# A change to a kernel

A Trainium2 kernel in raw Bass. Each change is traced through the code before it is run; then its result is given, and at the end why.

## The inputs

From the reference program:

~~~python
D_MODEL = 1024
BATCH = 1
SEQ = 256
DEPTH = 2
MIX_WIDTH = D_MODEL
GDN_HEADS = 4
GDN_HEAD_DIM = 128
GDN_WIDTH = GDN_HEADS * GDN_HEAD_DIM
GDN_CONV = 4
GDN_CHUNK = 64
NSA_HEADS = 8
NSA_KV_HEADS = 2
NSA_HEAD_DIM = 64
NSA_WIDTH = NSA_HEADS * NSA_HEAD_DIM
NSA_KV_WIDTH = NSA_KV_HEADS * NSA_HEAD_DIM
CMP_LEN = 32
CMP_STRIDE = 16
CMP_HIDDEN = 2 * NSA_HEAD_DIM
SEL_BLOCK = 64
N_SELECT = 16
WINDOW = 512
Q_BLOCK = 128
ROPE_THETA = 500000.0
ROT_DIM = NSA_HEAD_DIM // 4
D_FF = 2816
N_ADA = 9
NORM_EPS = 1e-6
IN_SIZES = (3 * GDN_WIDTH, GDN_WIDTH, GDN_HEADS, GDN_HEADS,
            NSA_WIDTH, NSA_KV_WIDTH, NSA_KV_WIDTH, NSA_KV_WIDTH,
            NSA_KV_WIDTH, NSA_KV_WIDTH, NSA_KV_WIDTH, 3 * NSA_HEADS)
IN_WIDTH = sum(IN_SIZES)
N_MIXERS = 2
N_META = 16
BLOCK = 128
EPS = 1e-6
NEG_INF = -1e30
FOX_HEADS = 16
FOX_HEAD_DIM = D_MODEL // FOX_HEADS
FOX_IN = 3 * D_MODEL + FOX_HEADS
FOX_FORGET_BIAS = 2.0
HG_HEADS = 8
HG_KEY_DIM = 128
N_GROUPS = 4
TOP_K = 2
def setup_inputs(seed=0):
    out = dict(first_inputs(seed))
    for name, value in second_inputs(seed + 1).items():
        if name != "x":
            out[name + "_2"] = value
    return out
def setup_inputs(seed=0):
    import zlib
    import numpy as np
    out = dict(_drawn_inputs(seed))
    spreads = {}
    factors = {'norm_g': 2.789,
     'gdn_norm_g': 5.031,
     'cmp_pe_k': 4.696,
     'nsa_norm_g': 4.081,
     'fox_norm_2': 3.613,
     'fox_b_f_2': 2.75,
     'fox_q_norm_2': 4.021,
     'fox_k_norm_2': 7.068,
     'hg_norm_2': 3.996,
     'hg_b_f_2': 64.0,
     'hg_lb_logits_2': 2.976,
     'hg_o_norm_2': 14.468,
     'moe_b_grp_2': 23.765,
     'moe_b_rt_2': 16.221,
     'moe_norm_2': 6.003}
    for name, (base, spread) in spreads.items():
        noise = np.random.default_rng([zlib.crc32(name.encode()), seed]).standard_normal(out[name].shape)
        drawn = base * np.exp(spread * noise) if base else spread * noise
        out[name] = jnp.asarray(drawn.astype(out[name].dtype))
    for name, factor in factors.items():
        out[name] = (out[name] * factor).astype(out[name].dtype)
    return out
~~~

## The kernel

This version passes the check below. Parts that the changes do not touch are left out, as marked.

~~~python
from contextlib import ExitStack
import numpy as np
import concourse.bass as bass
from concourse import mybir
P = 128
D = 1024
KC = D // P
T1 = 256
META = 16
T2 = T1 + META
DEPTH = 2
NADA = 9 * D // P
# ... lines 13 to 19 left out
FOXH, FOXD = 16, 64
# ... lines 21 to 24 left out
RING = 8
COLS = 256
# ... lines 27 to 39 left out
    at, out = 0, {}
# ... lines 41 to 44 left out
CONST, NCONST = layout([("ident", P), ("ones", P), ("upper", P), ("negrow", T2), ("strict", P), ("blk64", P),
# ... lines 46 to 58 left out
ADA_PART = KC * 3 * P // COLS
# ... lines 60 to 62 left out
def ada_share(l, i, step):
    for at, layer, first in (((0, 0), 0, ADA_PART), ((0, 1), 1, 0), ((1, 0), 1, FFN_SHARE)):
        if (l, i) == at:
            past = lambda n: first + min(2 * n, n + FFN_SHARE - 10, FFN_SHARE)
# ... lines 67 to 75 left out
def slab_plan(stages):
    out = []
    for st in stages:
# ... lines 79 to 88 left out
        elif st[0] == "mix":
            for p, i in enumerate(MIX_ORDER):
                out += [("cmpw", st[1], s, "pe") for s in range(2)] if p == 8 else []
                out += [("mixin", st[1], i, "pe")] + [("ada", st[1], n, "dve") for n in mix_share(st[1], p)]
            out += [("mixout", st[1], s, "pe") for s in range(4)]
        elif st[0] == "fox":
            out += [("foxin", 4 * part + g, "pe") for g in range(4) for part in range(3)]
            out += [("foxout", s, "pe") for s in range(4)]
        elif st[0] == "hg":
# ... lines 98 to 105 left out
def nth_slab(st, slab, n):
    return slab + n + (sum(MIX_ADA[st[1]][:n]) if st[0] == "mix" else 0)
def slab_width(s):
    return KC * 32 if s[0] == "mixin" and s[2] == 13 else SLAB
HG_LAST = tuple(range(2, 18, 2)) + (29, 30, 31, 32, 26, 28, 34, 36)
# ... lines 111 to 117 stand in the diff
    return [(w[0], int(w[1:])) for w in FOX_FILL.get(n, ())]
def paired(plan, i):
    return plan[i][0] in ("eup", "edown") and plan[i + 1:i + 2] and plan[i + 1][0] in ("eup", "edown") and i % 2 == 0
# ... lines 121 to 128 left out
def releases(plan):
    count = dict(up_done=0, y_done=0, ada_rows=0, ada_acc=0, proj_done=0, xu=0, xd=0)
    out = []
    for s in plan:
# ... lines 133 to 144 left out
        elif s[0] == "hgin":
            out.append(("proj_done", count["proj_done"] + HG_LAST[s[1]]))
            count["proj_done"] += HG_LAST[-1] if s[1] == 15 else 0
# ... lines 148 to 153 left out
        else:
            name, n = "proj_done", slab_jobs(s)
        count[name] += n
# ... lines 157 to 163 stand in the diff
    out = []
    if st[0] == "mix":
        out += [("nq", c, c // 2, c % 2 * P, "act") for c in range(4)]
        out += [("nk", 0, 2, 0, "act"), ("vc", 0, 2, P, "act")]
        for i, slab in ((1, 3), (2, 4)):
# ... lines 169 to 178 left out
        out += [("half", c, 16 + c // 2, c % 2 * P, "dve") for c in range(KC)]
        out += [("out", c, 16 + c // 2, c % 2 * P, "dve") for c in range(KC)]
    elif st[0] == "fox":
# ... lines 182 to 187 stand in the diff
        value = lambda t: [("hv", (i, t), 8 + i, 0, "act") for i in range(4)]
        gate = lambda c0: [("hgate", c, 12 + c // 2, c % 2 * P, "act") for c in range(c0, c0 + 4)]
# ... lines 190 to 196 left out
    for st in stages:
# ... lines 198 to 204 left out
def x_written(stages):
    out, steps, jobs, dve_jobs, h = [("x_in", 32)], 0, 0, 0, 0
    for st in stages:
# ... lines 208 to 213 left out
        elif st[0] in ("mix", "fox", "hg"):
            dve_jobs += sum(j[4] == "dve" for j in stage_jobs(st))
            out.append(("proj_dve", dve_jobs))
# ... lines 217 to 225 left out
def slab_array(s, a):
    k = s[0]
    part = lambda w, i, at=0: rows(w[:, at + i * COLS:at + (i + 1) * COLS], KC)
    if k == "ada":
        return part(a["ada_w"][s[1]], s[2])
# ... lines 231 to 261 left out
    two = lambda v: np.concatenate([v, v]).reshape(P, 1)
# ... lines 263 to 332 left out
def build(nc, ap, stages, marks):
    plan = slab_plan(stages)
    free, arrive = releases(plan), arrivals(plan)
    with ExitStack() as ctx:
# ... lines 337 to 357 left out
        ps = ctx.enter_context(nc.psum_tensor("ps", [P, 8, 512], F32))
        col = lambda name, i=0, n=1: vec[:, VEC[name][0] + i:VEC[name][0] + i + n]
        cst = lambda name, i=0, n=P: const[:, CONST[name][0] + i:CONST[name][0] + i + n]
        ident, ones, upper = cst("ident"), cst("ones"), cst("upper")
        eps = cst("eps", 0, 1)
        def view(at, *shape, whole=arena):
            n = int(np.prod(shape))
            v = whole[:, at:at + n]
            if len(shape) == 1:
                return v
            names = "abcd"[:len(shape)]
            return v.rearrange(f"p ({' '.join(names)}) -> p {' '.join(names)}", **dict(zip(names, shape)))
# ... lines 370 to 417 left out
        def stepper(engine, l=None, path="sparse"):
            eng = {"pe": nc.tensor, "act": nc.scalar, "dve": nc.vector}[engine]
            name = (lambda e: e + "_step") if l is None else (lambda e: f"{path}_{e}{l}")
            def mark(ins, *key):
                marks.put(name(engine), key)
                ins.then_inc(s[name(engine)], 1)
            def await_(other, *key):
                eng.wait_ge(s[name(other)], marks.value(name(other), key))
# ... lines 426 to 428 left out
        bank = lambda i, n=512: ps[:, i, 0:n]
# ... lines 430 to 437 left out
        DECT, LL, QE, KBE, VB, KD, ZC, EC, K2, Z30 = (14600, 15624, 16648, 17672, 18696, 19720, 20744, 20808, 20872, 21384)
        HC, VCMP = 11108, 11172
# ... lines 440 to 446 stand in the diff
        job_at = [0]
        for st_ in stages:
# ... lines 449 to 453 left out
        mix_jobs = [j[0:2] for j in stage_jobs(("mix", 0))]
# ... lines 455 to 457 left out
        def shares_of(st):
            if st[0] == "ffn":
                return (FFN_STEPS - 1, FFN_SHARE) if ada_share(*st[1:], 0)[2] else (0, 0)
            if st[0] == "mix":
# ... lines 462 to 465 left out
        before = lambda q, e: sum(j[4] == e for j in jobs[:job_at[q]])
        act_before = lambda q: before(q, "act")
        dve_before = lambda q: before(q, "dve")
        FY = 17672
        fox_order = [KC * part + 2 * g + c for g in range(4) for part in range(2) for c in range(2)]
        fox_chunk = lambda d: view(FQ, 2 * KC, T2)[:, fox_order[d]]
        fox_job = lambda d: 7 * (d // 4) + d % 4
        def fox_bank7_reader(w):
            last = FOX_BANK7[FOX_BANK7.index(w) - 1] if w != "s0" else None
            return last and ("fln" if last[0] == "s" else "y_att", int(last[1:]))
        def attn_units(st):
            if st[0] == "fox":
                return [(0, i, 2 * g + c) for g in range(4) for i in range(3) for c in range(2)]
            return [(br, i, j) for br in (1, 2, 0) for i in range(2) for j in range(4)]
        def score_bank(st, n, e, keys):
            return ps[:, (2 if st[0] == "fox" else 4) + e, 0:keys]
        def turn_bank(st, e, a, b):
            return ps[:, 4 + e, a:b] if st[0] == "fox" else ps[:, 6, e * T1 + a:e * T1 + b]
        def value_bank(st, n, e):
            return ps[:, 6 if st[0] == "fox" else 7, 64 * e:64 * e + 64]
        def attn_operands(st, br, i, j):
            if st[0] == "fox":
                vals = view(FV, 3, D)
# ... lines 489 to 499 left out
        HQ, HB, HK, HG, HV = 0, 2176, 4352, 6528, 8704
        HSC, HE, HTMP, HQE, HKD, HKDT, HST, HO, HLB, HEB = (11776, 12800, 13824, 14848, 15872, 16896, 17920, 18944,
# ... lines 502 to 524 left out
        part = lambda at, *shape: view(at, *shape, whole=arena_parts)
        HI_W = 5 * T1
        HH_HI = HI_W + HI_RING * SLAB
        hh_hi, hh_lo = part(HH_HI, KC, T1), part(HH_HI + KC * T1, KC, T1)
        hid_hi, hid_lo = part(HH_HI + 2 * KC * T1, 2, 2, T1), part(HH_HI + (2 * KC + 4) * T1, 2, 2, T1)
        def hi_slab(i, k=KC):
            return part(HI_W + split_at[i] % HI_RING * SLAB, k, SLAB // k)
        def split_seq(q, st):
            return [i for i in split_slabs if slab_at[q] <= i < slab_at[q + 1]] if st[0] == "ffn" else []
        def norm_of(st):
            if st[0] == "ffn" or st[0] == "mix":
                l, i = st[1], (1 if st[0] == "mix" else 2 * st[2])
                m = lambda j: (lambda k: mod[:, l, (3 * i + j) * KC + k:(3 * i + j) * KC + k + 1])
                return T1, m(1), m(0)
            name, at = {"final": ("final_g", 0), "fox": ("fox_g", 0), "hg": ("hg_g", 0)}.get(st[0], ("moe_g", None))
# ... lines 540 to 543 left out
        def sum_slab(eng, steps, i, n):
# ... lines 545 to 547 left out
            wt = slab_view(i)
            for k in range(KC):
                if k == 0:
                    ins = nc.vector.tensor_scalar(acc[:, n % 4, :], wt[:, 0, :], cond[:, 0:1], None, ALU.mult)
                else:
                    ins = nc.vector.scalar_tensor_tensor(out=acc[:, n % 4, :], in0=wt[:, k, :], scalar=cond[:, k:k + 1],
# ... lines 554 to 560 left out
        def _(pe):
# ... lines 562 to 567 left out
            mark, await_ = stepper("pe")
            def run_jobs(q, st, lo, hi, slab, job, rhs=h, h_at=None, behind=False):
                n = T1 if st[0] == "mix" else T2
# ... lines 571 to 577 stand in the diff
                            if sl == 3:
                                pe.wait_ge(s["ada_col"], shares_before(q))
                            mix_cols(q, st, sl - 3 and sum(MIX_ADA[st[1]][:sl - 2]), sum(MIX_ADA[st[1]][:sl - 1]))
# ... lines 581 to 586 stand in the diff
                    if kind == "cmp":
                        wt = slab_view(nth_slab(st, slab, sl), 16)
                        await_("dve", q, "kp", idx)
                        for i2 in range(16):
                            mm = nc.tensor.matmul(ps[0:32, b, 0:P], kp[:, idx, i2 // 8, i2 % 8], wt[:, i2, :], start=(i2 == 0), stop=(i2 == 15))
# ... lines 592 to 597 stand in the diff
                        if idx < 2:
                            await_("dve", q, "vb", idx)
                        for k in range(4, KC):
                            mm = nc.tensor.matmul(bank(4 + idx % 2, n), wt[:, k, c0:c0 + P], rhs[:, k, 0:n],
                                                  start=(k == 4), stop=(k == KC - 1))
                    elif kind in ("vtok", "gba", "fv", "hv"):
                        t = idx if kind == "gba" else idx[1]
                        at, size = (KT1 if st[0] == "mix" else KT2)[t]
                        width = {"vtok": P, "gba": 32}.get(kind, COLS)
                        if kind == "gba":
                            wt = ring[:, nth_slab(st, slab, sl) % RING, 0:KC * 32].rearrange("p (k n) -> p k n", k=KC)
                        for k in range(KC):
# ... lines 610 to 621 stand in the diff
            def pe_l2(q, l, idx, b):
                if idx % 2 == 0:
                    await_("act", q, "sq", idx // 2)
# ... lines 625 to 630 left out
            def pe_gr(q, l, t, b):
                for i in range(GH):
                    g1 = view(SMALL + 96, 8)[:, GH * t + i:GH * t + i + 1]
                    mm = nc.tensor.matmul(ps[:, b, i * P:(i + 1) * P], g1.to_broadcast([P, P]), upper, start=True, stop=True)
                return mm
            def pe_gk(q, l, t, b):
                await_("dve", q, "unitn", 3)
                for i in range(GH):
                    mm = nc.tensor.transpose(ps[:, b, i * P:(i + 1) * P], view(QO, 12, T1)[:, 4 + i, t * P:(t + 1) * P], ident)
# ... lines 640 to 646 left out
            def pe_ct(q, l, idx, b):
                taken(pe, q, "cmp", 1)
                for c in range(2):
                    mm = nc.tensor.transpose(ps[:, b, c * 32:(c + 1) * 32], z30[0:32, c], ident[0:32, 0:32])
# ... lines 651 to 659 left out
            def gdn_values(q):
                await_("act", q, "qkv", 2)
                for t in range(2):
                    for i in range(GH):
                        mm = nc.tensor.transpose(ps[:, 4 + t, i * P:(i + 1) * P],
                                                 view(QO, 12, T1)[:, 8 + i, t * P:(t + 1) * P], ident)
                    mark(mm, q, "vtok", t)
            def gdn(q, l, st, slab, job):
                qo = view(QO, 12, T1)
                half = lambda a, b: run_jobs(q, st, 45 + a, 45 + b, slab, job)
# ... lines 670 to 774 left out
            def nsa_rope(q, l):
                nqk = view(NQK, 7, T1)
                for j in range(7):
                    mm = nc.tensor.matmul(ps[:, 4 + j // 2, j % 2 * T1:j % 2 * T1 + T1], cst("rope"), nqk[:, j],
# ... lines 779 to 781 left out
            def attention(q, st):
                units = attn_units(st)
                pb, pt = view(PB, 2, 2, T2), view(PT, 2, 2, 3 * P)
                def scores(n):
                    br, i, j = units[n]
                    qt, kk, vv, tiles, keys = attn_operands(st, br, i, j)
# ... lines 788 to 790 left out
                    if st[0] == "fox" and n % 6 == 0:
                        await_("dve", q, "fn", n // 6 * 4 + 3)
                    for e in range(2):
                        o = score_bank(st, n, e, keys)[0:qn]
                        fox = st[0] == "fox"
                        mm = nc.tensor.matmul(o, qt[64 * e:64 * e + 64, at:at + qn], kk[64 * e:64 * e + 64, 0:keys],
# ... lines 797 to 804 stand in the diff
                    _, _, vv, tiles, keys = attn_operands(st, br, i, j)
                    qn = tiles[i][1]
                    await_("act", q, "exp", n)
                    if n >= 1:
                        await_("act", q, "pt", n - 1)
                    for e in range(2):
                        for c, (k0, kn, _) in enumerate(vv[e]):
                            mm = nc.tensor.transpose(turn_bank(st, e, c * P, c * P + qn)[0:kn], pb[0:qn, n % 2, e, k0:k0 + kn],
                                                     ident[0:qn, 0:qn])
                    mark(mm, q, "turn", n)
                def values(n):
                    br, i, j = units[n]
                    _, _, vv, tiles, keys = attn_operands(st, br, i, j)
# ... lines 818 to 821 left out
                    if st[0] == "fox" and n % 6 == 0:
# ... lines 823 to 837 left out
            def turn_outputs(q, st):
                for i, (at, qn) in enumerate(KT1):
                    await_("dve", q, "o_ready", i)
                    for c in range(4):
                        mm = nc.tensor.transpose(ps[:, 6 + i, c * P:c * P + qn], nsa_out[0:qn, i, c * P:(c + 1) * P],
                                                 ident[0:qn, 0:qn])
                    mark(mm, q, "y_att", i)
# ... lines 845 to 880 left out
            def hg_scan(q, st, slab, job):
                sc, kd, kdt, stt = view(HSC, 8, P), view(HKD, 8, P), view(HKDT, 8, P), view(HST, 8, P)
                qeb, hv = view(HQE, 8, P), view(HV, 3, D)
# ... lines 884 to 951 left out
            def token_rows(q, g):
                half, t = divmod(g, 3)
# ... lines 954 to 980 left out
            def gather(q, half, mark_at, wait_at, banks):
                hi, lo, pm = part(HTOK, 3, D), part(HTLO, 3, D), part(PM, 3, SLOTS)
                for t in range(3):
                    wait_at("dve", q, "pm", half, t)
                for k in range(KC):
                    wait_at("dve", q, "lo", 2 + 3 * (k // 4))
                    if k >= 4:
                        wait_at("act", q, "xs", half, k - 4)
# ... lines 989 to 1002 left out
            def sparse_pe(q, l, slab):
# ... lines 1004 to 1006 left out
                def up_part(e, k):
# ... lines 1008 to 1013 left out
                    for c in range(4):
                        for hh in range(2):
                            wt = slab_view(slab + up_at(e, k, hh), 4)
# ... lines 1017 to 1026 left out
                def down_part(e):
# ... lines 1028 to 1030 left out
                    for hh in range(2):
                        slab_here(pe, slab + down_at(e, hh))
                        wt = slab_view(slab + down_at(e, hh), 2)
# ... lines 1034 to 1085 left out
            def dense_pe(q, l, slab):
                steps = 2 * NE
                mark2, await2 = stepper("pe", l, "dense")
                def up(k):
                    ex, hh = divmod(k, 2)
                    for f in range(2):
# ... lines 1092 to 1094 left out
                        for j, b in ((0, 0), (1, 2)):
                            for kk in range(2):
# ... lines 1097 to 1099 left out
                                wt = slab_view(i, 4)
# ... lines 1101 to 1108 left out
                def down(k):
                    ex, hh = divmod(k, 2)
                    i = slab + down_at(ex, hh)
                    wt = slab_view(i, 2)
# ... lines 1113 to 1174 left out
            def ada_rows(i, n, b):
# ... lines 1176 to 1178 left out
                wt = slab_view(i)
# ... lines 1180 to 1184 left out
            def ada_cols(n, j):
                pe.wait_ge(s["ada_acc"], n + 1)
                pick = cst("sel", 0, 1) if n < ADA_PART else ones[:, 0:1]
                for f in range(2):
                    mm = nc.tensor.matmul(ps[:, 7, 300 + 2 * j + f:301 + 2 * j + f], acc[:, n % 4, f * P:(f + 1) * P],
                                          pick, start=True, stop=True)
# ... lines 1191 to 1236 left out
            for q, st in enumerate(stages):
# ... lines 1238 to 1272 left out
                elif st[0] == "mix":
                    job = job_at[q]
                    run_jobs(q, st, 0, 14, slab, job, h_at=("h_ready", n_ready - KC))
# ... lines 1276 to 1283 left out
                    run_jobs(q, st, 14, 16, slab, job)
                    await_("dve", q, "roped", 3)
                    scores(0)
                    for n_unit in range(n_units):
                        for i in MIX_STEPS[n_unit]:
                            run_jobs(q, st, i, i + 1, slab, job)
# ... lines 1290 to 1296 left out
                    run_jobs(q, st, 53, 61, slab, job, behind=True)
                    slab += 20
                elif st[0] == "fox":
                    job = job_at[q]
                    run_jobs(q, st, 0, 4, slab, job, h_at=("h_mul", n_mul - KC))
                    fox_logits(q)
                    for d in range(3):
                        run_jobs(q, st, 4 + d, 5 + d, slab, job)
                        fox_sum(q, d)
                    fox_forget(q)
                    fox_sum(q, 3)
# ... lines 1308 to 1320 stand in the diff
                                fox_turn(q, i)
# ... lines 1322 to 1328 stand in the diff
                    run_jobs(q, st, 0, 16, slab, job, h_at=("h_mul", n_mul - KC))
                    hg_scan(q, st, slab, job)
                    await_("dve", q, "y_hg")
                    run_jobs(q, st, 36, 44, slab, job, behind=True)
# ... lines 1333 to 1337 left out
        def _(act):
# ... lines 1339 to 1354 left out
            def take(j):
                act.wait_ge(s["proj_done"], j + 1)
# ... lines 1357 to 1373 left out
            def mix_task(q, st, i):
                kind, idx, _, _, _ = stage_jobs(st)[i]
# ... lines 1376 to 1378 left out
                if kind in ("qkv", "z"):
                    act.wait_ge(s["proj_done"], j + 1)
                    dst = view(QI, 12, T1 + 3)[:, idx, 3:] if kind == "qkv" else view(ZS, 4, T1)[:, idx]
                    nc.scalar.copy(dst, bank(b, T1)).then_inc(s["proj_act"], 1)
                elif kind == "cmp":
                    act.wait_ge(s["proj_done"], j + 1)
                    nc.scalar.copy(z30[0:32, idx], ps[0:32, b, 0:P]).then_inc(s["proj_act"], 1)
                elif kind == "ct":
                    act.wait_ge(s["proj_done"], j + 1)
                    mark(nc.scalar.activation(view(EC, 64), ps[:, b, 0:64], ACT.Exp, scale=-1.0), q, "ec")
                    nc.scalar.copy(view(ZC, 64), ps[:, b, 0:64]).then_inc(s["proj_act"], 1)
                elif kind == "cw":
                    act.wait_ge(s["proj_done"], j + 1)
# ... lines 1392 to 1394 left out
                elif kind == "gr":
                    act.wait_ge(s["proj_done"], j + 1)
                    mark(nc.scalar.activation(view(QE, 8, P)[:, 4 * idx:4 * idx + 4],
                                              ps[:, b, :].rearrange("p (a n) -> p a n", a=4), ACT.Exp), q, "eg", idx)
                elif kind == "l2":
                    act.wait_ge(s["proj_done"], j + 1)
# ... lines 1401 to 1414 left out
            def gdn(q, l):
# ... lines 1416 to 1439 left out
                await_("dve", q, "zero")
# ... lines 1441 to 1481 left out
            def attention(q, st):
# ... lines 1483 to 1485 left out
                scale = 0.125 if st[0] == "mix" else 1.0
                def exp(n):
                    br, i, j = units[n]
                    tiles, keys = attn_operands(st, br, i, j)[3:]
# ... lines 1490 to 1496 left out
                def copy(n):
                    br, i, j = units[n]
                    _, _, vv, tiles, keys = attn_operands(st, br, i, j)
# ... lines 1500 to 1514 left out
            def nsa_root(q):
                for i in range(2):
                    r8 = nsa_rms[:, 8 * i:8 * i + 8]
                    await_("dve", q, "oss", i)
                    mark(nc.scalar.activation(r8, r8, ACT.Ln, scale=1.0 / 64, bias=eps), q, "orms0", i)
                    await_("act", q, "orms0", i)
                    mark(nc.scalar.activation(r8, r8, ACT.Exp, scale=-0.5), q, "orms", i)
            def take_outputs(q, st):
                for i, (at, qn) in enumerate(KT1):
                    await_("pe", q, "y_att", i)
                    src = ps[:, 6 + i, :].rearrange("p (a n) -> p a n", a=4)[:, :, 0:qn]
                    mark(nc.scalar.activation(h[:, 4:8, at:at + qn], src, ACT.Copy, scale=col("nsa_g", st[1])),
                         q, "y_att", i)
            def square(q, d):
                act.wait_ge(s["proj_dve"], dve_before(q) + d + 1)
# ... lines 1530 to 1532 left out
            def root(q, d):
                await_("pe", q, "fss", d)
                mark(nc.scalar.activation(sq[:, d % 8, :], bank(7, T2), ACT.Ln, scale=1.0 / FOXD, bias=eps), q, "fln", d)
                await_("act", q, "fln", d)
                mark(nc.scalar.activation(sq[:, d % 8, :], sq[:, d % 8, :], ACT.Exp, scale=-0.5), q, "frn", d)
            def value_in(q, job, i):
                idx = stage_jobs(("fox",))[i][1]
                act.wait_ge(s["proj_done"], job + i + 1)
                size = KT2[idx[1]][1]
                nc.scalar.copy(view(FV, 3, D)[0:size, idx[1], idx[0] * COLS:(idx[0] + 1) * COLS],
                               ps[0:size, (job + i) % 2, 0:COLS]).then_inc(s["proj_act"], 1)
            def fox_forget(q):
                a, b = view(LF + 48, 3, FOXH), view(LF + 96, 3, FOXH)
                for t, (at, size) in enumerate(KT2):
                    await_("dve", q, "fabs", t)
                    mark(nc.scalar.activation(b[0:size, t], b[0:size, t], ACT.Exp), q, "fe", t)
                for t, (at, size) in enumerate(KT2):
                    await_("act", q, "fe", t)
# ... lines 1551 to 1557 stand in the diff
            def hg_act(q, job, st):
                hq, hk, hb, hgt = view(HQ, KC, T2), view(HK, KC, T2), view(HB, KC, T2), view(HG, KC, T2)
                lbs = view(HLB, 4, KC)
                await_("dve", q, "lb0")
                mark(nc.scalar.activation(lbs[:, 0:2], lbs[:, 0:2], ACT.Exp), q, "lb")
                def take(i):
                    kind, idx, _, _, _ = stage_jobs(st)[i]
                    act.wait_ge(s["proj_done"], job + i + 1)
                    src = bank((job + i) % (4 if kind == "hq" else 2), T2)
                    if kind == "hq" and idx < KC:
                        ins = nc.scalar.activation(hq[:, idx], src, ACT.Silu)
                    elif kind == "hq":
                        ins = nc.scalar.activation(hk[:, idx - KC], src, ACT.Sigmoid, bias=col("hg_bf", idx - KC))
                    elif kind == "hv":
# ... lines 1572 to 1585 left out
                for t, (at, n) in enumerate(KT2):
                    levels = n.bit_length() - 1
                    def decay(lev):
# ... lines 1589 to 1591 left out
                        nc.scalar.activation(v[:, :, :, 0], v[:, :, :, 0], ACT.Exp, scale=-1.0)
# ... lines 1593 to 1644 left out
            def take_sorted(q, half, mark_at, wait_at, banks):
                xs = view(XS, KC, SLOTS + W)
                for k in range(KC):
                    wait_at("pe", q, "xs", half, k)
# ... lines 1649 to 1682 left out
            def route(q, l):
# ... lines 1684 to 1686 left out
                for g in range(6):
                    half, t = divmod(g, 3)
# ... lines 1689 to 1695 left out
            def dense_act(q, l):
                steps = 2 * NE
                mark2, await2 = stepper("act", l, "dense")
                def gates(e):
                    w(f"gb_ps{l}", e + 1, 4)
                    nc.scalar.copy(view(GBC, 2, T2)[:, e % 2], bank(6, T2)).then_inc(s[f"gb_ready{l}"], 1)
                def step(k):
# ... lines 1703 to 1706 left out
                    for f in range(2):
# ... lines 1708 to 1714 left out
                        nc.scalar.activation(sil[:, f, 0:T2], bank(f, T2), ACT.Silu).then_inc(s[f"d_silu{l}"], 1)
# ... lines 1716 to 1735 left out
            def norm_root(q, n_norm, n):
# ... lines 1737 to 1744 left out
                nc.scalar.activation(rstd[:, 0:n], rstd[:, 0:n], ACT.Exp, scale=-0.5).then_inc(s["rstd_ready"], 1)
# ... lines 1746 to 1763 left out
            for q, st in enumerate(stages):
# ... lines 1765 to 1773 left out
                n, scale, shift = norm_of(st)
# ... lines 1775 to 1799 left out
                elif st[0] == "mix":
                    job = job_at[q]
                    qi, zs, nqk = view(QI, 12, T1 + 3), view(ZS, 4, T1), view(NQK, 7, T1)
                    def evict(i):
                        kind, idx, _, _, eng = stage_jobs(st)[i]
                        if eng != "act":
                            return
                        act.wait_ge(s["proj_done"], job + i + 1)
                        dst = {"qkv": lambda: qi[:, idx, 3:], "nq": lambda: nqk[:, idx], "z": lambda: zs[:, idx],
                               "nk": lambda: nqk[:, 4 + idx], "vc": lambda: view(VC, T1)}[kind]()
                        nc.scalar.copy(dst, bank((job + i) % 4, T1)).then_inc(s["proj_act"], 1)
# ... lines 1811 to 1815 left out
                    mark(nc.scalar.activation(view(SMALL + 128, 2, 28), view(SMALL, 2, 32)[:, :, 0:28], ACT.Exp,
                                              scale=-1.0), q, "sg")
# ... lines 1818 to 1872 left out
        def _(dve):
# ... lines 1874 to 1909 left out
            def y_out(q, st, job, first, n):
                for c in range(KC):
                    dve.wait_ge(s["proj_done"], job + first + c + 1)
# ... lines 1913 to 1918 left out
                    ins.then_inc(s["proj_dve"], 1)
# ... lines 1920 to 1941 left out
            def gdn_decays(q, t, b):
# ... lines 1943 to 1952 left out
                nc.vector.tensor_tensor(gl[:, 4 * t:4 * t + 4], last, gc[:, 4 * t:4 * t + 4], ALU.subtract)\
                    .then_inc(s["proj_dve"], 1)
# ... lines 1955 to 1965 left out
            def gdn_keys(q, t, j):
# ... lines 1967 to 1976 left out
                dve.wait_ge(s["proj_done"], j + 1)
                nc.vector.tensor_tensor(view(KD, 8, P)[:, s4], src, along(SMALL + 240, t), ALU.mult)
                nc.vector.tensor_tensor(view(KBE, 8, P)[:, s4], src, along(SMALL + 256, t), ALU.mult)\
                    .then_inc(s["proj_dve"], 1)
# ... lines 1981 to 1985 left out
            def gdn_lower(q, t, j):
                dd = view(LL, 8, P)
                dve.wait_ge(s["proj_done"], j + 1)
# ... lines 1989 to 1994 left out
                ins.then_inc(s["proj_dve"], 1)
            def mix_task(q, st, i):
                kind, idx, _, _, _ = stage_jobs(st)[i]
# ... lines 1998 to 2003 left out
                elif kind == "gc":
                    dve.wait_ge(s["proj_done"], j + 1)
                    nc.vector.tensor_copy(view(SMALL + 216, 8), ps[:, j % 4, 0:8]).then_inc(s["proj_dve"], 1)
# ... lines 2007 to 2020 left out
            def y_half(q, st, job, lo, hi):
                for c in range(lo, hi):
                    dve.wait_ge(s["proj_done"], job + 45 + c + 1)
                    xd = x[:, c, T2 - T1:T2]
                    nc.vector.scalar_tensor_tensor(out=xd, in0=bank(4 + c % 2, T1), scalar=gate_col(st[1], 1, c), in1=xd,
                                                   op0=ALU.mult, op1=ALU.add).then_inc(s["proj_dve"], 1)
            def gdn(q, l, job):
# ... lines 2028 to 2078 left out
                await_("dve", q, "zero")
# ... lines 2080 to 2124 left out
            def attention(q, st):
                units = attn_units(st)
                pb, stat = view(PB, 2, 2, T2), view(STAT, 4, 3, 2)
                scale = 0.125 if st[0] == "mix" else 1.0
                fox = st[0] == "fox"
                oacc = view(OACC, 3, KC * P) if fox else nsa_out
                def softmax_max(n):
                    br, i, j = units[n]
                    tiles, keys = attn_operands(st, br, i, j)[3:]
# ... lines 2134 to 2165 left out
                    mark(nc.vector.tensor_scalar(stat[0:qn, n % 4, 1], stat[0:qn, n % 4, 0], -scale, None, ALU.mult),
                         q, "nm", n)
                def output(n):
                    br, i, j = units[n]
                    tiles, keys = attn_operands(st, br, i, j)[3:]
# ... lines 2171 to 2178 left out
                    if not fox:
# ... lines 2180 to 2202 left out
            def nsa_scale(q, i):
                o = nsa_out[:, i].rearrange("p (a n) -> p a n", a=8)
                await_("act", q, "orms", i)
                mark(nc.vector.tensor_tensor(o, o, nsa_rms[:, 8 * i:8 * i + 8].rearrange("p (a n) -> p a n", n=1).to_broadcast([P, 8, 64]),
                                             ALU.mult), q, "o_ready", i)
            def fox_in(q, job, d):
# ... lines 2209 to 2214 stand in the diff
                mark(nc.vector.scalar_tensor_tensor(out=fox_chunk(d), in0=fox_chunk(d), scalar=g, in1=sq[:, d % 8, :],
                                                    op0=ALU.mult, op1=ALU.mult), q, "fn", d)
            def fox_forget(q):
                lf, a, b = view(LF, 3, FOXH), view(LF + 48, 3, FOXH), view(LF + 96, 3, FOXH)
                for t, (at, size) in enumerate(KT2):
                    await_("pe", q, "fl", t)
                    mark(nc.vector.tensor_tensor(a[0:size, t], ps[0:size, 4 + t, 0:FOXH], col("fox_bf_row", 0, FOXH)[0:size],
                                                 ALU.add), q, "fu", t)
                    await_("dve", q, "fu", t)
                    mark(nc.vector.scalar_tensor_tensor(out=b[0:size, t], in0=a[0:size, t], scalar=-1.0, in1=a[0:size, t],
                                                        op0=ALU.mult, op1=ALU.min), q, "fabs", t)
                for t, (at, size) in enumerate(KT2):
# ... lines 2227 to 2232 stand in the diff
                    mark(nc.vector.tensor_copy(view(CQ, 3, FOXH)[0:size, t], ps[0:size, 4 + t, 0:FOXH]), q, "cqc", t)
            def hg_dve(q, job):
# ... lines 2235 to 2238 left out
                nc.vector.tensor_tensor(lbs[:, 0], col("hg_lb", 0, KC), lbs[:, 2], ALU.subtract)
                mark(nc.vector.tensor_tensor(lbs[:, 1], col("hg_lb", KC, KC), lbs[:, 2], ALU.subtract), q, "lb0")
# ... lines 2241 to 2264 left out
                def masked(t, n, lev):
                    wide = min(n, 32)
                    await_("pe", q, "hs", t, lev)
                    m = cst("near", 32 * (lev + 1), wide)[0:n].rearrange("p (a n) -> p a n", a=1).to_broadcast([n, 8, wide])
# ... lines 2269 to 2274 left out
                    part = hg_tmp[0:n, lev % 2, :, 0:wide]
# ... lines 2276 to 2348 left out
            def low_rows(q, g):
                half, t = divmod(g, 3)
# ... lines 2351 to 2355 left out
            def place(q, half):
                io = cst("iota", half * T2, T2)
                for t, (at, size) in enumerate(KT2):
# ... lines 2359 to 2361 left out
                    await_("dve", q, "p2", half, t)
# ... lines 2363 to 2468 left out
                mark(nc.vector.tensor_reduce(index, cand, X_AXIS, ALU.max), q, name + "idx")
# ... lines 2470 to 2505 left out
            def dense_dve(q, l):
# ... lines 2507 to 2525 left out
                def dense_add(k):
                    for d in range(KC):
# ... lines 2528 to 2533 left out
                        nc.vector.tensor_tensor(x[:, d], bank(4 + d % 2, T2), x[:, d], ALU.add).then_inc(s["moe_x"], 1)
# ... lines 2535 to 2586 left out
            def split_lo(i):
                dve.wait_ge(s["w_hi"], split_at[i] + 1)
                wt = slab_view(i)
# ... lines 2590 to 2618 left out
            def rope_tables():
                pos = arena[:, 0:T1].bitcast(I32)
                ang, turns, whole, r = (arena[:, T1 * i:T1 * (i + 1)] for i in range(1, 5))
# ... lines 2622 to 2644 left out
            for q, st in enumerate(stages):
# ... lines 2646 to 2650 left out
                n, scale, shift = norm_of(st)
# ... lines 2652 to 2694 left out
                elif st[0] in ("mix", "fox", "hg"):
                    job = job_at[q]
                    if st[0] == "mix":
                        l = st[1]
                        mark(nc.vector.memset(view(QI, 12, T1 + 3)[:, :, 0:3], 0.0), q, "pad")
                        for p in range(6):
                            for i, (kind, idx, sl, _, eng) in enumerate(stage_jobs(st)[:14]):
                                if eng == "dve" and sl == p:
                                    dve.wait_ge(s["proj_done"], job + i + 1)
                                    if kind == "vtok":
                                        ins = nc.vector.tensor_copy(view(VT, 2, 2, P)[:, idx[0], idx[1]],
                                                                    bank((job + i) % 4, P))
                                    else:
                                        ins = nc.vector.tensor_copy(view(SMALL, 2, 32)[:, idx], bank((job + i) % 4, 32))
                                    ins.then_inc(s["proj_dve"], 1)
# ... lines 2710 to 2737 left out
                        gdn(q, l, job)
                    elif st[0] == "hg":
# ... lines 2740 to 2745 stand in the diff
                        await_("dve", q, "qg")
                        for d in range(3):
# ... lines 2748 to 2753 stand in the diff
                        n_units = len(attn_units(st))
                        softmax_max(0)
                        for n_unit in range(n_units):
# ... lines 2757 to 2760 left out
                            for what, i in fox_work(n_unit):
                                if what == "j" and stage_jobs(st)[i][0] == "fq":
# ... lines 2763 to 2770 stand in the diff
def kernel(**inputs):
    import concourse.bacc as bacc
# ... lines 2773 to 2776 left out
    for _ in range(2):
        nc = bacc.Bacc("TRN2", target_bir_lowering=False, num_devices=1)
        ap = {n: nc.dram_tensor(n, a.shape, mybir.dt.from_np(a.dtype), kind="ExternalInput").ap()
              for n, a in arrays.items()}
        ap["outT"] = nc.dram_tensor("outT", (P, KC * T1), F32, kind="ExternalOutput").ap()
# ... lines 2782 to 2786 left out
~~~

## The check

Each version is built for the chip and then run in the instruction-level simulator with its race detector on. The run must end, and the outputs must be finite and agree with the reference within bounds. A version can fail by a data race, a semaphore race, a deadlock, NaN or inf, wrong values, a read of memory that it has not written, or a refusal by the build. The simulator fills memory that was never written with NaN and refuses most reads of bytes that still belong to an earlier tile.

## Change 1, to the kernel above

~~~diff
--- before.py
+++ after.py
@@ -111,7 +111,8 @@
 FOX_FILL = {0: ("s4", "j11"), 1: ("s5", "j12"), 2: ("s6", "j13"), 3: ("s7", "j14"), 4: ("j15",),
             6: ("j16", "s8"), 7: ("j17", "s9"), 8: ("j18", "s10"), 9: ("j19", "s11", "t0"), 10: ("j20", "t1"), 11: ("j21",),
             12: ("j22", "s12"), 13: ("j23", "s13"), 14: ("j24", "t2"), 15: ("j25", "s14"), 16: ("j26", "s15"),
-            17: ("j27", "t3"), 20: ("t4",), 21: ("t5",)}
+            17: ("j27", "t3"), 18: ("h0", "h1"), 19: ("h2",), 20: ("t4", "h3"), 21: ("t5", "h4"), 22: ("h5",), 23: ("h6",),
+            24: ("h7",)}
 FOX_SQUARE = {6: (8,), 7: (9,), 8: (10,), 9: (11,), 12: (12,), 13: (13,), 14: (14,), 15: (15,)}
 FOX_BANK7 = [f"s{d}" for d in range(4)] + [w for n in sorted(FOX_FILL) for w in FOX_FILL[n] if w[0] in "st"] + ["t6", "t7"]
 def fox_work(n):
@@ -157,7 +158,7 @@
         out.append((name, count[name]))
     return out
 def slab_jobs(s):
-    return {"mixin": (2, 2, 3, 3, 2, 2, 6, 6, 2, 2, 2, 3, 3, 2), "cmpw": (1, 4), "mixout": (10, 2, 2, 2),
+    return {"mixin": (2, 2, 3, 3, 2, 2, 6, 6, 2, 2, 2, 3, 3, 2), "cmpw": (1, 4), "mixout": (10, 2, 2, 2), "foxout": (10, 2, 2, 2),
             "foxin": (2,) * 8 + (3,) * 4,
             "hgin": (2,) * 8 + (3,) * 4 + (2,) * 4}.get(s[0], (2,) * 4)[s[-2]]
 def stage_jobs(st):
@@ -182,6 +183,7 @@
         for g in range(4):
             out += [("fq", KC * part + 2 * g + c, 3 * g + part, c * P, "dve") for part in range(2) for c in range(2)]
             out += [("fv", (g, t), 3 * g + 2, 0, "act") for t in range(3)]
+        out += [("half", c, 12 + c // 2, c % 2 * P, "dve") for c in range(KC)]
         out += [("out", c, 12 + c // 2, c % 2 * P, "dve") for c in range(KC)]
     elif st[0] == "hg":
         out += [("hq", c, c // 2, c % 2 * P, "act") for c in range(2 * KC)]
@@ -440,7 +442,7 @@
         TT, OT, NW, STATE, VN = 11300, 12324, 13348, 13860, 7204
         ATT = DECT
         k2, kp, z30 = view(K2, 2, 2, P), view(KC2, 2, 2, 8, 32), view(Z30, 2, P)
-        FQ, FK, FV, LF, CQ, NCUM = 0, 2176, 4352, 7424, 7568, 7616
+        FQ, FK, FV, LF, CQ, NCUM, PICK = 0, 2176, 4352, 7424, 7568, 7616, 7888
         PB, PT, RTMP, STAT = (11300, 12388, 13924, 14500)
         OACC = 14600
         hid_v = view(VN, 8, P)
@@ -571,7 +573,7 @@
                 seen = None
                 for i, (kind, idx, sl, c0, _) in list(enumerate(stage_jobs(st)))[lo:hi]:
                     j = job + i
-                    turns = 2 if kind in ("hv", "hgate", "fq", "fv") else 4
+                    turns = 2 if kind in ("hv", "hgate", "fq", "fv") or (st[0], kind) == ("fox", "half") else 4
                     b = j % turns
                     if sl != seen:
                         if st[0] == "mix" and 3 <= sl < 6:
@@ -581,6 +583,8 @@
                         slab_here(pe, nth_slab(st, slab, sl))
                         seen = sl
                     back = 2 if kind == "half" else turns
+                    if (st[0], kind) == ("fox", "out") and idx == 0:
+                        back = 1
                     if j >= back:
                         pe.wait_ge(s[job_read[j - back][0]], job_read[j - back][1])
                     wt = slab_view(nth_slab(st, slab, sl))
@@ -592,6 +596,12 @@
                     elif kind in ("l2", "gc", "gr", "gk", "kk", "ct", "cw"):
                         mm = {"l2": pe_l2, "gc": pe_gc, "gr": pe_gr, "gk": pe_gk, "kk": pe_kk, "ct": pe_ct,
                               "cw": pe_cw}[kind](q, st[1], idx, b)
+                    elif (st[0], kind) == ("fox", "half"):
+                        if idx == 0:
+                            await_("act", q, "y_att", 3)
+                        for k in range(4):
+                            mm = nc.tensor.matmul(bank(b, n), wt[:, k, c0:c0 + P], rhs[:, k, 0:n], start=(k == 0),
+                                                  stop=(k == 3))
                     elif kind == "half":
                         if idx == 0:
                             await_("act", q, "y_att", 1)
@@ -610,12 +620,14 @@
                             mm = nc.tensor.matmul(ps[0:size, b, 0:width], rhs[:, k, at:at + size],
                                                   wt[:, k, c0:c0 + width], start=(k == 0), stop=(k == KC - 1))
                     else:
-                        ks = range(4 if (st[0], kind) == ("mix", "out") else KC)
+                        ks = range(KC)
+                        if kind == "out" and st[0] in ("mix", "fox"):
+                            ks = range(4) if st[0] == "mix" else range(4, KC)
                         for k in ks:
                             if h_at and i == 0:
                                 pe.wait_ge(s[h_at[0]], h_at[1] + k + 1)
                             mm = nc.tensor.matmul(bank(b, n), wt[:, k, c0:c0 + P], rhs[:, k, 0:n],
-                                                  start=(k == 0), stop=(k == ks[-1]))
+                                                  start=(k == ks[0]), stop=(k == ks[-1]))
                     mm.then_inc(s["proj_done"], 1)
                     if behind:
                         ss_behind(q + 1, idx)
@@ -797,8 +809,8 @@
                                               start=True, stop=not fox)
                         if fox:
                             head = 2 * j + e
-                            mm = nc.tensor.matmul(o, ident[0:FOXH, head:head + 1].to_broadcast([FOXH, qn]),
-                                                  view(NCUM, T2)[0:FOXH, 0:keys], start=False, stop=True)
+                            mm = nc.tensor.matmul(o, part(PICK, FOXH)[0:48, head:head + 1].to_broadcast([48, qn]),
+                                                  part(NCUM, T2)[0:48, 0:keys], start=False, stop=True)
                     mark(mm, q, "s", n)
                 def turn(n):
                     br, i, j = units[n]
@@ -1308,13 +1320,15 @@
                     run_jobs(q, st, 7, 11, slab, job)
                     scores, piece, n_units = attention(q, st)
                     await_("dve", q, "cqc", 2)
-                    await_("act", q, "ncum")
+                    await_("dve", q, "nc1")
                     scores(0)
                     for n_unit in range(n_units + 1):
                         piece(n_unit)
                         for what, i in fox_work(n_unit):
                             if what == "j":
                                 run_jobs(q, st, i, i + 1, slab, job)
+                            elif what == "h":
+                                run_jobs(q, st, 28 + i, 29 + i, slab, job, rhs=view(FY, KC, T2))
                             elif what == "s":
                                 fox_sum(q, i)
                             else:
@@ -1322,7 +1336,7 @@
                     fox_turn(q, 6)
                     fox_turn(q, 7)
                     await_("act", q, "y_att", 7)
-                    run_jobs(q, st, 28, 36, slab, job, rhs=view(FY, KC, T2), behind=True)
+                    run_jobs(q, st, 36, 44, slab, job, rhs=view(FY, KC, T2), behind=True)
                     slab += 16
                 elif st[0] == "hg":
                     job = job_at[q]
@@ -1551,7 +1565,8 @@
                     mark(nc.scalar.activation(b[0:size, t], b[0:size, t], ACT.Ln, bias=1.0), q, "fl", t)
             def fox_keys(q):
                 await_("pe", q, "ck")
-                mark(nc.scalar.activation(view(NCUM, T2)[0:FOXH], ps[0:FOXH, 2, 0:T2], ACT.Copy, scale=-1.0), q, "ncum")
+                await_("dve", q, "nc0")
+                mark(nc.scalar.activation(part(NCUM, T2)[0:FOXH], ps[0:FOXH, 2, 0:T2], ACT.Copy, scale=-1.0), q, "ncum")
             def fox_output(q, c):
                 await_("pe", q, "y_att", c)
                 mark(nc.scalar.copy(view(FY, KC, T2)[:, c], bank(7, T2)), q, "y_att", c)
@@ -2209,6 +2224,10 @@
                 i = job + fox_job(d)
                 dve.wait_ge(s["proj_done"], i + 1)
                 nc.vector.tensor_copy(fox_chunk(d), bank(i % 2, T2)).then_inc(s["proj_dve"], 1)
+            def fox_half(q, job, c):
+                i = job + 28 + c
+                dve.wait_ge(s["proj_done"], i + 1)
+                nc.vector.tensor_tensor(x[:, c], bank(i % 2, T2), x[:, c], ALU.add).then_inc(s["proj_dve"], 1)
             def fox_norm(q, d):
                 await_("act", q, "frn", d)
                 g = view(STAT + 40, 1) if fox_order[d] < KC else col("kg")
@@ -2227,6 +2246,16 @@
                     await_("act", q, "fl", t)
                     mark(nc.vector.scalar_tensor_tensor(out=lf[0:size, t], in0=a[0:size, t], scalar=0.0, in1=b[0:size, t],
                                                         op0=ALU.min, op1=ALU.subtract), q, "lf", t)
+            def fox_picks(q):
+                zero = part(NCUM, T2)[0:32]
+                nc.vector.tensor_copy(part(PICK, FOXH)[0:32], ident[0:32, 0:FOXH])
+                nc.vector.tensor_copy(part(PICK, FOXH)[32:48], ident[32:48, 32:48])
+                mark(nc.vector.tensor_scalar(zero, cst("negrow", 0, T2)[0:32], 0.0, None, ALU.mult), q, "nc0")
+            def fox_low_keys(q):
+                await_("act", q, "ncum")
+                mark(nc.vector.scalar_tensor_tensor(out=part(NCUM, T2)[32:48], in0=ps[0:FOXH, 2, 0:T2], scalar=-1.0,
+                                                    in1=part(NCUM, T2)[0:FOXH].bitcast(F32), op0=ALU.mult,
+                                                    op1=ALU.subtract), q, "nc1")
             def fox_rows(q):
                 for t, (at, size) in enumerate(KT2):
                     await_("pe", q, "cq", t)
@@ -2740,6 +2769,7 @@
                         hg_dve(q, job)
                     else:
                         mark(nc.vector.tensor_scalar(view(STAT + 40, 1), col("qg"), 0.125, None, ALU.mult), q, "qg")
+                        fox_picks(q)
                         for d in range(4):
                             fox_in(q, job, d)
                         fox_forget(q)
@@ -2748,6 +2778,7 @@
                             fox_norm(q, d)
                         fox_rows(q)
                         fox_norm(q, 3)
+                        fox_low_keys(q)
                         for d in range(4, 8):
                             fox_in(q, job, d)
                         softmax_max, output = attention(q, st)
@@ -2763,8 +2794,11 @@
                                     fox_in(q, job, i // 7 * 4 + i % 7)
                                 elif what == "s":
                                     fox_norm(q, i)
+                                elif what == "h":
+                                    fox_half(q, job, i)
                         output(n_units - 1)
-                    first = {"mix": 53, "fox": 28, "hg": 36}[st[0]]
+                        fox_half(q, job, 7)
+                    first = {"mix": 53, "fox": 36, "hg": 36}[st[0]]
                     for i in split_seq(q + 1, stages[q + 1])[0:2]:
                         split_lo(i)
                     y_out(q, st, job, first, n)
~~~

### Trace

1. The hunks, in order.
- `FOX_FILL` gains h0..h7 at units 18 to 24.
- `slab_jobs` gives foxout (10, 2, 2, 2).
- `stage_jobs` adds eight fox "half" jobs on slabs 12..15, before "out".
- `PICK` is at 7888 in the arena.
- `run_jobs`: two banks for fox half; back = 1 for the first fox out; a half branch over k 0..3 waiting for y_att 3; out over k 4..7.
- `scores`: the forget term has 48 rows through `part`.
- The PE waits for nc1, runs the h work, and moves out to jobs 36..43.
- ACT `fox_keys` waits for nc0 and writes through `part`.
- DVE gains `fox_half`, `fox_picks`, `fox_low_keys`, their calls, and first = 36.

2. Job numbers. The four groups give 4·(4+3) = 28 jobs, 0..27. Halves are 28..35 and outs 36..43. The PE runs `28 + i, 29 + i` for h and `36, 44` for out. DVE uses `job + 28 + c` and first = 36. All four agree. The stage grows by 8, so later banks modulo 2 and 4 do not shift.

3. Slab release. Slab 12 serves half 0,1 and out 0,1. Slab 12 is free after 28 + 10 = 38 jobs, which is out 1 (job 37). Slabs 13, 14, 15 follow at 40, 42, 44, after out 3, 5, 7. `s[-2]` of ("foxout", s, "pe") is s, so the tuple is indexed correctly. Can all four be held at once? RING is 8, and slab 15 needs the slot of slab 7, whose jobs end before j27 at unit 17. The load of h6's slab is therefore not blocked.

4. Banks of the halves. `turns` is 2, so b = j % 2, and `fox_half` reads `bank(i % 2, T2)` with the same global i. Half 0 waits for job 26's read, half 1 for job 27's (both fv, read by ACT in the same two banks), and half 2 for half 0. Attention holds banks 2,3 (scores), 4,5 (turn), 6 (values) and 7 (sums and output turns). No bank is shared.

5. Change from two banks to four. Out 0 has j % 4. Take job % 4 = 0: out 0 is in bank 0 and out 1 in bank 1, last used by half 6 (job 34) and half 7 (job 35). With back 4, out 0 would wait only for half 4. The new `back = 1` makes it wait for half 7, so both banks are read before out 0, and PE order covers out 1. With job % 4 = 2 the outs begin in bank 2, and the same wait still precedes them all. Banks 2,3 last held scores of unit 23; their readers precede exp, turn, values and y_att 7, which the PE awaits. Closed.

6. The sums. Half takes `range(4)` with start at k == 0, stop at 3. Out takes `range(4, KC)` with `start=(k == ks[0])`, so start falls at k = 4. Mix out keeps 0..3. The two fox parts meet in x through two additions. Half reads FY chunks 0..3, which ACT wrote by y_att 3; out waits for y_att 7.

7. Read after write on x in DVE: `fox_half(7)` writes x[:,7], and `y_out` reads x afterwards. Each y_out waits for proj_done of its out job; out 0 was issued after a wait for half 7's proj_dve. That chain orders all eight additions by semaphore, not just by queue order. Earlier readers of x, in the norm, precede h and hence every job.

8. Does any order of the h work lock? At unit 18 the PE runs piece(18), then h0, waiting for y_att 3. t3 stood at unit 17 and concerns head pair 3, units 6..11. DVE waits for h0 and h1 in its unit 18; h1 needs j27's ACT read, already listed at 17. h2 (19) needs half 0's read at 18. h6 (23) needs half 4's read at 21. Unit 24 exists only in the PE loop, `range(n_units + 1)`; DVE runs 0..23, then `output(n_units - 1)` and `fox_half(q, job, 7)`. All eight are read once, in order. DVE increments are 16 + 8 + 8, the number of its dve jobs, so `x_written` and `before` agree.

9. ACT also walks `fox_work`, but its loop is left out; whether "h" falls into a branch there cannot be read. FOX_BANK7 filters on "st", so h does not disturb the bank 7 chain.

10. Forget term. PICK rows 0..15 are the identity. Rows 16..31 are ident[16:32, 0:16], zero. Rows 32..47 are ident[32:48, 32:48], identity. NCUM rows 0..31 are zeroed first; ACT then puts -cum into 0..15 after nc0; DVE puts -cum - high into 32..47. The product is high + low = -cum. Is any of the 48 rows unwritten? 16..31 hold the zero from `fox_picks`, so none. `negrow` times 0.0 is zero while its entries are finite; its filling is not printed, and NEG_INF is -1e30.

11. Space and operands. NCUM ends at 7616 + 272 = 7888, PICK at 7904, below PB at 11300 and above FV's end at 7424. The DVE output starts at partition 32 with inputs at 0. Only one input is in PSUM and one in SBUF, so neither the one-PSUM-input limit nor the quadrant hang in the Trainium skill's VectorE page applies. The `.bitcast(F32)` keeps the 272 width only if `arena_parts` is a 4-byte type; its declaration is left out.

12. Same bytes, two engines: bank 2 is read by ACT, then by DVE after `await_("act", q, "ncum")`, so there is no overlap of the kind the PSUM page warns of. The PE waits for nc1 before scores(0) rewrites bank 2. nc1 follows ncum and, on DVE, the PICK copies.

13. Could `fox_low_keys` lock? DVE now waits for ACT's ncum before fox_in 4..7. ncum needs the PE's ck and nc0. nc0 comes at DVE's stage start. Where ck is issued and where `fox_keys` stands against squares 4..7 are in lines left out; squares 4..7 before `fox_keys` would close a cycle, but no printed line shows it.

14. `fox_picks` writes arena words while the stage begins. DVE reaches it after its own norm work for this stage, which depends on the previous stage's final x and so on its matmuls. The neighbouring write of STAT + 40 sits at the same point.

15. Weighing. No printed fault remains. Two residual risks are unseen: ACT's treatment of "h", and its order around `fox_keys`. The riskiest printed access is out 0 and out 1 reusing the half banks, closed by `back = 1` with the wait on `job_read[j - back]`. The forecast is a pass.

Verdict before the run: it passes the check (chance of passing: 79 in 100).

### Result

The version failed with a data race.

~~~text
PsumBankConflict: PSUM bank conflict (core 0): PE WRITE(ps) and the earlier PE WRITE(ps) both use PSUM bank 3, partitions 0-31, and nothing orders them: the earlier instruction is PE instruction #8968 and engine PE is only synchronized with PE instructions through #8954. PSUM collision: two Tensor Engine matmuls from different row tiles (stationary operands at SBUF partitions 64 and 0, tiling mode 64x128) write the same PSUM bank quadrant (partitions 0-127 and 0-127) without ordering. The PE array runs different row tiles of one tiling mode concurrently; on trn2 this is NRT error 1004 (PSUM_COLLISION) at 4 or more fp32 columns per matmul and silently wrong sums at 1-2 columns.
Prior Instruction I-11233 :  PE Matmult out=[dt.float32@ps_set+1536:[[4096, 128], [1, 144]]] in=[dt.float32@arena_set+1387136:[[21640, 64], [1, 144]], dt.float32@arena_set+1384976:[[21640, 64], [1, 128]]] start_tensor_calc=True stop_tensor_calc=False tile_size=(64, 128) tile_position=(64, 0) 
Current Instruction I-11234 :  PE Matmult out=[dt.float32@ps_set+1536:[[4096, 128], [1, 144]]] in=[dt.float32r@arena_parts_set+7616:[[21640, 48], [1, 144]], dt.float32r@arena_parts_set+7889:[[21640, 48], [0, 128]]] start_tensor_calc=False stop_tensor_calc=True tile_size=(64, 128) tile_position=(0, 0)  update:S[pe_step]++1
~~~

## Trying a fix

Both accesses are PE matmuls into bank 3, which `score_bank` gives fox for e = 1. The prior one is the key product on `64 * e:64 * e + 64`: 64 rows, tile_size (64, 128), position (64, 0). The current one is the forget term: offset 7889 is PICK + 1, head 1, 48 rows, also tile_size (64, 128), but position (0, 0). Two row tiles of one mode thus write one bank with only queue order between them. The old 16-row term fits a 32-row tile and 48 rows do not, so widening it to 48 set this off. For e = 0 both tiles start at row 0. A repair must leave the 64-row mode: 128 rows do so, with zeros in the added rows. Separate 16-row products at partitions 0 and 32 would again be different row tiles. The printed half and out jobs use full 128-row operands.

~~~diff
--- before.py
+++ after.py
@@ -810,6 +810,6 @@
                         if fox:
                             head = 2 * j + e
-                            mm = nc.tensor.matmul(o, part(PICK, FOXH)[0:48, head:head + 1].to_broadcast([48, qn]),
-                                                  part(NCUM, T2)[0:48, 0:keys], start=False, stop=True)
+                            mm = nc.tensor.matmul(o, part(PICK, FOXH)[:, head:head + 1].to_broadcast([P, qn]),
+                                                  part(NCUM, T2)[:, 0:keys], start=False, stop=True)
                     mark(mm, q, "s", n)
                 def turn(n):
@@ -2248,8 +2248,9 @@
                                                         op0=ALU.min, op1=ALU.subtract), q, "lf", t)
             def fox_picks(q):
-                zero = part(NCUM, T2)[0:32]
+                zero = part(NCUM, T2)
                 nc.vector.tensor_copy(part(PICK, FOXH)[0:32], ident[0:32, 0:FOXH])
-                nc.vector.tensor_copy(part(PICK, FOXH)[32:48], ident[32:48, 32:48])
-                mark(nc.vector.tensor_scalar(zero, cst("negrow", 0, T2)[0:32], 0.0, None, ALU.mult), q, "nc0")
+                nc.vector.tensor_copy(part(PICK, FOXH)[32:64], ident[32:64, 32:48])
+                nc.vector.tensor_copy(part(PICK, FOXH)[64:P], ident[64:P, 0:FOXH])
+                mark(nc.vector.tensor_scalar(zero, cst("negrow", 0, T2), 0.0, None, ALU.mult), q, "nc0")
             def fox_low_keys(q):
                 await_("act", q, "ncum")
~~~

The forget term becomes a 128-row matmul, outside the 64-row mode of the key products. Every PICK row is written once; added rows are zero in PICK and NCUM, so the sum stays high + low. The low write to rows 32..47 follows the zeroing through nc0 and ncum. No column is added. New risk: `negrow` must be finite on all 128 partitions. The run stopped in early scores, so ACT's unseen handling of the h work remains untested. A pass is likelier than not. Chance of passing: 77 in 100.

The patched version passed the check.

The run bears out the row-tile cause, and that `negrow` is finite over 128 partitions and the h work ends correctly in the simulator; the patched version was not run on a chip. The patch cures the fault: the forget term leaves the 64-row mode. No part of the change is lost. The try's "A repair must leave the 64-row mode" is too strong: a forget term for e = 1 whose operands start at partition 64 would share the key product's row tile, and a wait by the second matmul on a semaphore that the first increments would order the two.

## Why change 1 failed

The rule that decides the case stands in the message and on the Trainium skill's PSUM page: different row tiles of one tiling mode may not write one bank and quadrant together, and software must order them. Before the change the 16-row `ident[0:FOXH, ...]` operand likely ran in a 32-row mode, outside that rule; its tile size is not printed. By that page a chip would be harmed, with error 1004 at this width.

The trace in hindsight. The `scores` hunk was listed in step 1, but its array placement was never visited. Step 10 followed only the values: "The product is high + low = -cum." It never asked whether two accumulating matmuls in TensorE program order are safe in one bank. Step 4, "No bank is shared", compared job banks with attention banks and never two matmuls within one bank.

The printed lines and the PSUM page sufficed: `kk[64 * e:64 * e + 64, 0:keys]` moves with e, `[0:48, ...]` does not, and 48 rows no longer fit a 32-row tile. Step 11 tested partition starts for the VectorE instructions only.

Step 15's "No printed fault remains" is therefore false, and its choice of `back = 1` as the riskiest access missed this one. The job, slab and bank counts of steps 2, 3 and 5 hold on a recount, and the patched version passes with them unchanged.

To carry over. When a change alters the contraction rows or the start partition of a matmul, and another matmul writes the same bank, accumulating or not, work out each one's row tile from its start partition and row count. Different row tiles of one mode may not write the same bank and quadrant unordered.
